# Two-block hybrid layer: retention, attention, convolution mixers and gated FFNs

A Trainium2 kernel in Tile, and a series of changes to it. Each change is traced through the code, then its result is given.

The kernel runs 512 tokens and 16 meta tokens through two blocks, each a mixer followed by a gated FFN, with normalization around both. `Stream` loads weight blocks in plan order, and ScalarE and VectorE split each into a high and a low `F32R` tile. TensorE forms most products from three matmuls in PSUM, which ScalarE and VectorE drain. `Order` estimates engine times and emits the deferred ScalarE, VectorE and transpose work between the matmuls, while `Ring.tile` forces pending readers before it reuses a tile. Semaphores and slot waits are generated from the tracked accesses; the four-slot pools `whp` and `wlp` limit how far the split may run ahead.

## The inputs

The reference program's inputs, by name, type and shape:

~~~text
x: float32 [1, 512, 1024]
meta_tokens: float32 [16, 1024]
w_in: float32 [1, 1024, 11264]
w_ret_out: float32 [1, 2048, 1024]
w_sb_out: float32 [1, 1024, 1024]
w_out: float32 [1, 1024, 1024]
w_ffn_in: float32 [1, 1024, 5632]
w_ffn_out: float32 [1, 2816, 1024]
norm_mix_pre: float32 [1, 1024]
norm_mix_post: float32 [1, 1024]
norm_ffn_pre: float32 [1, 1024]
norm_ffn_post: float32 [1, 1024]
meta_tokens_2: float32 [16, 1024]
pre_mix_norm_2: float32 [1, 1024]
w_in_2: float32 [1, 1024, 2560]
conv_a_w_2: float32 [1, 3, 512]
conv_b_w_2: float32 [1, 31, 512]
conv_b_bias_2: float32 [1, 512]
ln_b_gain_2: float32 [1, 512]
ln_b_bias_2: float32 [1, 512]
w_out_2: float32 [1, 1024, 1024]
post_mix_norm_2: float32 [1, 1024]
pre_ffn_norm_2: float32 [1, 1024]
w_gate_2: float32 [1, 1024, 2816]
w_up_2: float32 [1, 1024, 2816]
w_down_2: float32 [1, 2816, 1024]
post_ffn_norm_2: float32 [1, 1024]
~~~

## The kernel

This version passes the check below. Parts that the changes do not touch are left out, as marked.

~~~python
from contextlib import ExitStack
import numpy as np
import concourse.bass as bass
import concourse.tile as tile
from concourse import mybir
from concourse.masks import make_identity
F32 = mybir.dt.float32
F32R = mybir.dt.float32r
BF16 = mybir.dt.bfloat16
AF = mybir.ActivationFunctionType
ALU = mybir.AluOpType
PSUM = bass.MemoryType.PSUM
D = 1024
T = 512
NM = 16
L = T + NM
H_R = 4
FT = 22
HALF = L // 2
RQ, RK, RV, RG, SQ, SK, SV, GA, GB = 0, 1024, 2048, 4096, 6144, 7168, 8192, 9216, 10240
PARTWISE = ("hT_", "Y_", "mT_", "yT_", "ysb_", "gg_", "z_", "v_", "st0", "st1", "hn")
LOOK = 1200.0
SLACK = 4000.0
STEP = 1000.0
G_NAMES = ["norm_mix_pre", "norm_mix_post", "norm_ffn_pre", "norm_ffn_post",
           "pre_mix_norm_2", "post_mix_norm_2", "pre_ffn_norm_2", "post_ffn_norm_2"]
def _blk(name, r0, nk, c0, ncol):
    return ("B", name, r0, nk, c0, ncol)
def _feat(name, c0):
    return _blk(name, 0, 8, c0, 128)
def make_plan():
    p = []
# ... lines 33 to 81 left out
    return p
def pack_weights(inputs, plan):
    out = np.empty((len(plan), 128, 1024), np.float32)
    for i, s in enumerate(plan):
# ... lines 86 to 108 left out
class Later:
    def __init__(self, engine, deadline, n, ins, fn, after, ring):
        self.engine, self.deadline, self.n, self.ins, self.fn, self.done = engine, deadline, n, ins, fn, False
        self.after, self.ring = after, ring
class Order:
    def __init__(self):
        self.now, self.n, self.tasks = 0.0, 0, []
        self.clock, self.ready, self.used = {}, {}, {}
        self.banks = {}
        self.waiting, self.readers, self.maker = [], {}, {}
    def op(self, engine, cost, outs, ins):
        t = max([self.clock.get(engine, 0.0)] + [
            self.ready.get(x.tensor.name, 0.0) + (210.0 if self.maker.get(x.tensor.name) == engine == "vec" else 130.0)
            for x in ins] + [u + 130.0 for x in ins for e, u in self.banks.get(x.tensor.name, {}).items() if e != engine]) + cost
        self.clock[engine] = t
        for x in ins:
            if x.tensor.space == PSUM:
                self.banks.setdefault(x.tensor.name, {})[engine] = t
            self.used[x.tensor.name] = t
        for x in outs:
            self.maker[x.tensor.name] = engine
            self.ready[x.tensor.name] = t + (2200.0 if engine == "dma" else 0.0)
    def left(self, *tiles):
        return max(0.0, max(self.ready.get(x.tensor.name, 0.0) for x in tiles) + 100.0 - self.now)
    def need(self, *tiles):
        self.now += self.left(*tiles)
    def spawn(self, gen, delay=0.0):
        t = [self.now + delay, self.n, gen, False]
        self.n += 1
        self.tasks.append(t)
        return t
    def later(self, delay, fn):
        def gen():
            fn()
            return
            yield
        return self.spawn(gen(), delay)
    def _next(self):
        return min((t for t in self.tasks), key=lambda t: (t[0], t[1]), default=None)
# ... lines 148 to 154 left out
    def _advance(self, t):
# ... lines 156 to 159 left out
        except StopIteration:
            t[3] = True
            self.tasks.remove(t)
    def when(self, engine, slack, ins, fn, src=(), into=None, after=0.0, ring=None):
        e = Later(engine, self.now + slack, self.n, ins, fn, after, ring)
        self.n += 1
        self.waiting.append(e)
        for x in src:
            self.readers.setdefault(x.tensor.name, []).append(e)
# ... lines 169 to 171 left out
    def at(self, e):
        return max([e.after] + [self.ready.get(x.tensor.name, 0.0) + 130.0 for x in e.ins])
    def run(self, e):
        self.waiting.remove(e)
        e.fn()
        e.done = True
# ... lines 178 to 183 left out
    def dispatch(self):
        while True:
            c = [e for e in self.waiting if e.engine == "pe" and self.at(e) <= self.now and (e.ring is None or e.ring.free())]
            if not c:
                break
            self.run(min(c, key=lambda e: (e.deadline, e.n)))
        for engine in ("act", "vec"):
            while True:
                free = max(self.clock.get(engine, 0.0), self.now)
                if free > self.now + LOOK:
                    break
                c = [e for e in self.waiting if e.engine == engine and self.at(e) <= free + 100.0]
                if not c:
                    break
                self.run(min(c, key=lambda e: (e.deadline, e.n)))
    def until(self, cond):
        while not cond():
            t = self._next()
            self.now = max(self.now, min(t[0] if t else 1e18, self.now + 100.0))
            self.tick()
    def done(self, t):
        self.until(lambda: t[3])
    def finish(self, entries):
        self.until(lambda: all(e.done for e in entries))
class Engine:
    def __init__(self, engine, order, name):
        self.engine, self.order, self.name = engine, order, name
    def cost(self, op, out, ins, kw):
        n = 1
# ... lines 213 to 216 left out
        if self.name == "act":
            extra = sum(100.0 for k in ("accum_out", "scale", "bias") if hasattr(kw.get(k), "tensor"))
            return (51.0 if ins[0].tensor.space == PSUM else 93.0) + 0.834 * n + extra
        if self.name == "pool":
            return 470.0 if op == "tensor_tensor" else 60.0 + 0.5 * n
        sb = [x for x in ins if x.tensor.space != PSUM]
        m = max([n] + [int(np.prod(x.shape[1:])) for x in ins])
        if op in ("tensor_copy", "tensor_scalar") and len(sb) == len(ins):
            return 70.0 + 0.52 * m
        return 70.0 + 1.04 * m + (60.0 if op == "scalar_tensor_tensor" and len(sb) == len(ins) else 0.0)
    def __getattr__(self, op):
        f = getattr(self.engine, op)
        def call(*args, **kw):
            aps = [x for x in list(args) + list(kw.values()) if hasattr(x, "tensor")]
# ... lines 231 to 236 left out
class Ring:
    def __init__(self, pool, order, bufs):
        self.pool, self.order, self.bufs, self.live = pool, order, bufs, []
    def tile(self, shape, dt, **kw):
        if len(self.live) == self.bufs:
            old = self.live.pop(0)
            self.order.force(self.order.readers.pop(old, []))
            self.order.now = max(self.order.now, self.order.used.get(old, 0.0) + 100.0)
        t = self.pool.tile(shape, dt, **kw)
        self.live.append(t.tensor.name)
        return t
    def free(self):
        od, live = self.order, self.live
        return len(live) < self.bufs or (all(e.done for e in od.readers.get(live[0], []))
                                         and od.used.get(live[0], 0.0) + 100.0 <= od.now)
class Stream:
    def __init__(self, sync, act, vec, order, raw, pool_hi, pool_lo, src, plan, n_raws):
        self.sync, self.act, self.vec, self.order, self.raw, self.pools, self.src, self.plan = sync, act, vec, order, raw, (pool_hi, pool_lo), src, plan
        self.n_raws = n_raws
        self.n_raw = self.n_split = self.n_got = 0
        self.raws, self.parts, self.place = {}, {}, {}
    def load(self, upto):
        while self.n_raw < min(upto, len(self.plan)):
            t = self.raw.tile([128, 1024], F32, tag="wr", name="wr")
            self.sync.dma_start(out=t, in_=self.src[self.n_raw])
            self.raws[self.n_raw] = t
            self.n_raw += 1
    def split(self, upto, wait=True):
        while self.n_split < min(upto, len(self.plan)):
            self.load(self.n_split + 1)
            n, work = self.n_split, []
            raw = self.raws.pop(n)
            pools = self.place.get(n, self.pools)
            hi = pools[0].tile([128, 1024], F32R, tag="wh", name="wh")
            lo = pools[1].tile([128, 1024], F32R, tag="wl", name="wl")
            slack = 5000.0 * (n - self.n_got + 1) - SLACK
            def high(n=n, hi=hi, lo=lo, raw=raw, work=work, slack=slack):
                self.act.activation(hi, raw, AF.Copy)
                self.order.when("vec", slack, (hi,), lambda: low(n, hi, lo, raw), (), work)
            def low(n, hi, lo, raw):
                self.vec.tensor_tensor(lo, raw, hi.bitcast(F32), op=ALU.subtract)
                self.load(n + 1 + self.n_raws)
            self.order.when("act", slack, (raw,), high, (), work)
            if wait:
                self.order.force(work)
            self.parts[n] = (hi, lo, work)
            self.n_split += 1
    def ahead(self, n):
        self.split(self.n_got + n, wait=False)
    def get(self, spec, ahead=2):
        assert self.plan[self.n_got] == spec, (self.plan[self.n_got], spec)
        self.split(self.n_got + 1)
        hi, lo, work = self.parts.pop(self.n_got)
        self.order.force(work)
        self.n_got += 1
        self.split(self.n_got + ahead, wait=False)
        return hi, lo
def body(tc, io, plan):
    nc = tc.nc
    with ExitStack() as ctx:
        pers = ctx.enter_context(tc.tile_pool(name="pers", bufs=1))
        rawp = ctx.enter_context(tc.tile_pool(name="rawp", bufs=3))
        whp = ctx.enter_context(tc.tile_pool(name="whp", bufs=4))
        wlp = ctx.enter_context(tc.tile_pool(name="wlp", bufs=4))
        gpool = ctx.enter_context(tc.tile_pool(name="gpool", bufs=2))
        stat = ctx.enter_context(tc.tile_pool(name="stat", bufs=8))
# ... lines 303 to 307 left out
        A = slice(None)
        def cs(c0, n):
            return slice(c0, c0 + n)
        def pr(x, *idx):
            return (x[0][idx], x[1][idx])
        def stall(*xs):
            for x in xs:
                if not x.tensor.name.startswith(PARTWISE):
                    od.now = max(od.now, od.ready.get(x.tensor.name, 0.0) + 100.0)
        def mm(out, a, b, start, stop):
            stall(a, b)
            nc.tensor.matmul(out, lhsT=a, rhs=b, start=start, stop=stop)
            od.now += max(107.0, out.shape[-1] / 2.38)
            od.ready[out.tensor.name] = od.now
        def mm3(out, a, b, start, stop):
            mm(out, a[0], b[0], start, False)
            mm(out, a[0], b[1], False, False)
            mm(out, a[1], b[0], False, stop)
        def transpose(out, x):
            p = x.shape[0]
            stall(x)
            nc.tensor.transpose(out, x, ident[:p, :p])
            od.now += 107.0
            od.ready[out.tensor.name] = od.now
        def split(hi, lo, src):
            act.activation(hi, src, AF.Copy)
            vec.tensor_tensor(lo, src, hi.bitcast(F32), op=ALU.subtract)
        def load_g(i):
            g = gpool.tile([128, 1024], F32, tag="g", name="g")
            sync.dma_start(out=g, in_=io["g"][i])
            return g
        def small(tag, n=1):
            return stat.tile([128, n], F32, tag=tag, name=tag)
        def rstd_var(v, P=128):
            r = small("rstd")
            pool.tensor_tensor(r[:P], v, mhalf[:P], op=ALU.pow)
            return r[:P]
        def rstd(a, b, P=128):
            v = small("var")
            if b is None:
                vec.tensor_scalar(v[:P], a, 1e-5, None, op0=ALU.add)
            else:
                vec.tensor_scalar(v[:P], a, b, 1e-6, op0=ALU.add, op1=ALU.add)
            return rstd_var(v[:P], P)
        def square_mean(out, x, s):
            act.activation(out, x, AF.Square, scale=1.0 / 32, accum_out=s)
        def to_hT(hn, P, col0, pspool, tag, extra=None):
            for hf in range(2):
                ps = pspool.tile([128, 512], F32, tag=tag, name="ps_t")
                v = ps.rearrange("p (k t) -> p k t", k=4)[:, :, 0:P]
                for k in range(4):
                    transpose(v[:, k, :], hn[:P, cs(512 * hf + 128 * k, 128)])
                ks = cs(4 * hf, 4)
                hi, lo = hT_hi[:, ks, cs(col0, P)], hT_lo[:, ks, cs(col0, P)]
                split(hi, lo, v)
                if extra is not None:
                    vec.tensor_copy(extra[:, ks, 0:P], hi.bitcast(F32))
                    vec.tensor_copy(extra[:, ks, 32:32 + P], lo.bitcast(F32))
        def pre_norm(x, P, g, col0, work, pspool, tag="t", extra=None, bufs=2):
            hn = work.tile([128, 1024], F32, tag="hn", name="hn", bufs=bufs)
            ss = []
            for hf in range(2):
                s = small("ssq%d" % hf)
                square_mean(hn[:P, cs(512 * hf, 512)], x[:, cs(512 * hf, 512)], s[:P])
                ss.append(s[:P])
            r = rstd(ss[0], ss[1], P)
            yield od.left(r) - 300.0
            for hf in range(2):
                c = cs(512 * hf, 512)
                vec.scalar_tensor_tensor(hn[:P, c], x[:, c], r, g[:P, c], op0=ALU.mult, op1=ALU.mult)
            yield od.left(hn) - 600.0
            to_hT(hn, P, col0, pspool, tag, extra)
        def when_norm(x, P, g, col0, into, after=0.0):
            hn = NH.tile([128, 1024], F32, tag="hn", name="hn")
            ss = []
            def square(hf):
                s = small("ssq%d" % hf)
                square_mean(hn[:P, cs(512 * hf, 512)], x[:, cs(512 * hf, 512)], s[:P])
                ss.append(s[:P])
                if len(ss) == 2:
                    od.when("vec", STEP, ss, stats, (hn, x), into)
            def stats():
                r = rstd(ss[0], ss[1], P)
                for hf in range(2):
                    od.when("vec", STEP, (r,), lambda hf=hf: scale(hf, r), (hn, x), into)
            def scale(hf, r):
                c = cs(512 * hf, 512)
                vec.scalar_tensor_tensor(hn[:P, c], x[:, c], r, g[:P, c], op0=ALU.mult, op1=ALU.mult)
                od.when("pe", STEP, (hn,), lambda: turn(hf), (hn,), into, 0.0, PT)
            def turn(hf):
                ps = PT.tile([128, 512], F32, tag="t", name="ps_t")
                v = ps.rearrange("p (k t) -> p k t", k=4)[:, :, 0:P]
                for k in range(4):
                    transpose(v[:, k, :], hn[:P, cs(512 * hf + 128 * k, 128)])
                ks = cs(4 * hf, 4)
                when_split(hT_hi[:, ks, cs(col0, P)], hT_lo[:, ks, cs(col0, P)], v, into)
            for hf in range(2):
                od.when("act", STEP, (x,), lambda hf=hf: square(hf), (hn, x), into, after)
        def when_split(hi, lo, src, into):
            def high():
                act.activation(hi, src, AF.Copy)
                od.when("vec", STEP, (hi,), lambda: vec.tensor_tensor(lo, src, hi.bitcast(F32), op=ALU.subtract), (src,), into)
            od.when("act", STEP, (src,), high, (src,), into)
        def half(src, g, t, into, then):
            s = small("ssh")
            def square():
                square_mean(t, src, s)
                od.when("vec", STEP, (src,), mult, (src, t), into)
            def mult():
                vec.tensor_tensor(t, src, g, op=ALU.mult)
                then(s)
            od.when("act", STEP, (src,), square, (src, t), into)
        def finish(c, t, s, dst, then, into):
            left = [2]
            def stats():
                r = rstd(s[0], s[1])
                for i in range(2):
                    od.when("vec", STEP, (r, t[i]), lambda i=i: add(i, r), (t[i],), into)
# ... lines 426 to 438 left out
        def xfeat(spec, P, act=None, act0=NM):
            w = ws.get(spec)
            ps = P.tile([128, 512], F32, tag="mm", name="ps_x")
            featT(w, [(ps, act0, T)], act or hT)
            return ps
        def lfeat(spec, P, then=None):
            w = ws.get(spec)
            out = []
            for i in range(2):
                ps = P.tile([128, 512], F32, tag="mm", name="ps_l")[:, 0:HALF]
# ... lines 449 to 453 left out
        def zeroed(tp, shape, n):
            ts = [tp.tile(shape, F32R, name="st%d" % i, tag="st%d_%d" % (i, shape[1])) for i in range(n)]
            for t in ts:
                pool.memset(t.bitcast(F32), 0.0)
            return ts
        def stack(t, hi2, lo, src):
            act.activation(t[0:16], src, AF.Copy)
            act.activation(t[hi2:hi2 + 16], src, AF.Copy)
            vec.tensor_tensor(t[lo:lo + 16], src, t[0:16].bitcast(F32), op=ALU.subtract)
        def nat_block(base, emit_x, emit_m, P, amid=None, ahead=2):
# ... lines 464 to 467 left out
            for c in range(4):
                ps = P.tile([128, 512], F32, tag="mm", name="ps_n")
# ... lines 470 to 475 left out
            if emit_m is not None:
                ps = P.tile([128, 512], F32, tag="mm", name="ps_m")
# ... lines 478 to 485 left out
                ma = mwork.tile([16, 256], F32, tag="ma", name="ma")
                act.activation(ma, ps[32:48, 0:256], AF.Copy)
                mb = mwork.tile([16, 256], F32, tag="mb", name="mb")
# ... lines 489 to 491 left out
        mwork = mixer1.enter_context(tc.tile_pool(name="mwork", bufs=1))
        mst = mixer1.enter_context(tc.tile_pool(name="mstp", bufs=1)).tile([128, 8, 48], F32R, name="mst")
        front = ExitStack()
        F = front.enter_context(tc.tile_pool(name="F", bufs=1, side="right"))
        x0 = [F.tile([128, 1024], F32, tag="xin%d" % c, name="xin") for c in range(5)]
        for hf in range(2):
            sync.dma_start(out=x0[0][:, cs(512 * hf, 512)], in_=io["x"][0:128, cs(512 * hf, 512)])
        g = load_g(0)
        ws.load(1)
        sync.dma_start(out=x0[1], in_=io["x"][128:256])
        ws.load(2)
        sync.dma_start(out=x0[2], in_=io["x"][256:384])
        sync.dma_start(out=x0[3], in_=io["x"][384:512])
        sync.dma_start(out=x0[4][:NM], in_=io["meta"])
        maskf = mwork.tile([128, 128], F32, name="maskf")
        sync.dma_start(out=maskf, in_=io["mask"])
        ws.load(3)
        ones = F.tile([128, 512], BF16, name="ones")
        nc.gpsimd.memset(ones, 1.0)
        ident = pers.tile([128, 128], F32, name="ident")
        make_identity(nc, ident)
        mhalf = pers.tile([128, 1], F32, name="mhalf")
        pool.memset(mhalf, -0.5)
        pool.memset(mst.bitcast(F32), 0.0)
        hT_hi = pers.tile([128, 8, L], F32R, name="hT_hi")
        hT_lo = pers.tile([128, 8, L], F32R, name="hT_lo")
# ... lines 518 to 520 left out
        def open_ysb():
            p = ysb_stack.enter_context(tc.tile_pool(name="ysbp", bufs=1, side="right"))
            ysb.extend([p.tile([128, 8, 512], F32R, name="ysb_hi"), p.tile([128, 8, 512], F32R, name="ysb_lo")])
            sgp.append(ysb_stack.enter_context(tc.tile_pool(name="sgp", bufs=5, side="right")))
        def gate_b(m, pool):
            ps = xfeat(_feat("w_in", GB + 128 * m), pool)
            sgb[m] = sgp[0].tile([128, 512], F32, tag="sgb", name="sgb")
            act.activation(sgb[m], ps, AF.Sigmoid)
        with tc.tile_pool(name="S", bufs=2) as S, tc.tile_pool(name="SC", bufs=1) as SC, \
                tc.tile_pool(name="SZ", bufs=2, space=PSUM) as SZ, tc.tile_pool(name="SP", bufs=1, space=PSUM) as SP, \
                tc.tile_pool(name="SP2", bufs=3, space=PSUM) as SP2:
            PA, PR, PZ, P2 = Ring(SP, od, 1), Ring(SP, od, 2), Ring(SZ, od, 2), Ring(SP2, od, 3)
            def warm_up(n):
                ps = P2.tile([128, 512], F32, tag="mm", name="ps_w")
                for _ in range(n):
                    mm(ps, ones[:, 0:128], ones, True, True)
            vms, aMs = zeroed(SC, [80, 128], 4), zeroed(SC, [80, 512], 2)
            qkv, st = {}, {"heads": 0}
            norms = [pre_norm(x0[c][:P_], P_, g, NM + 128 * c if c < 4 else 0, F, PZ, "z", extra=mst if c == 4 else None, bufs=5)
                     for c, P_ in enumerate((128, 128, 128, 128, NM))]
            def norm_on(c):
                if c < 5:
                    next(norms[c], None)
            def norm_ahead(c):
                norm_on(c + 1)
                norm_on(c + 2)
                norm_on(c + 3)
                if c in (1, 3):
                    ws.ahead((c + 1) // 2)
                if c == 3:
                    front.close()
# ... lines 552 to 564 left out
                def run():
                    first()
                    od.when("vec", slack, (mid,), second, (src,), into)
                od.when("act", slack, (src,), run, (src,), into)
            def all_done(entries):
                return all(e.done for e in entries)
            def stage_a(n):
# ... lines 572 to 575 left out
                W = NM + 128 * (i + 1)
                be = S.tile([128, L], F32, tag="be", name="be", bufs=4)
                om = S.tile([128, L + 2], F32, tag="om", name="om", bufs=2)
                left = []
                pool.memset(om[:, W:W + 1], 1.0)
                for a0, a1 in ([(0, W)] if W <= 512 else [(HALF, L), (0, HALF)]):
                    z = PZ.tile([128, 512], F32, tag="z", name="z")
# ... lines 583 to 599 left out
            def stage_b(n, part):
                hd, i = units[n]
                be, aM = bes[n], aMs[hd % 2]
                if i == 0:
                    st["aT"] = [S.tile([128, 1920], F32R, tag=x, name=x) for x in ("aT_hi", "aT_lo")]
# ... lines 605 to 608 left out
                tr = PR.tile([128, 512], F32, tag="tr", name="tr", bufs=2)
# ... lines 610 to 622 left out
                def low():
                    vec.tensor_tensor(d[1], src, d[0].bitcast(F32), op=ALU.subtract)
                    if part == 0:
                        vec.tensor_tensor(aM[64:80, c], tm, aM[0:16, c].bitcast(F32), op=ALU.subtract)
# ... lines 627 to 633 left out
            def stage_c(hd, aT):
# ... lines 635 to 637 left out
                av = PA.tile([128, 512], F32, tag="av", name="av")
                def high(j):
                    mm(av[:, 128 * j:], v[:, j, hh].rearrange("p a e -> p (a e)"), aT[0][:, 512 * j:384 * j + 512],
                       j == 0, j == 3)
                def low(j):
                    mm(av[0:64, 128 * j:], v[:, j, hh, 0], aT[1][:, 512 * j:384 * j + 512], False, False)
# ... lines 644 to 646 left out
                if hh == 0:
                    st["y2"] = S.tile([128, T], F32, tag="y2", name="y2", bufs=1)
# ... lines 649 to 676 left out
            maskb = SC.tile([128, 128], BF16, name="maskb")
            vec.tensor_copy(maskb, maskf)
            identb = SC.tile([128, 128], BF16, name="identb")
# ... lines 680 to 682 left out
            def v_tile(p):
                vs[p] = S.tile([128, 4, 2, 2, 64], F32R, tag="v", name="v", bufs=3), vms[p % 4]
                return vs[p]
            def turn_v(p, vT):
                v, vm = v_tile(p)
                pv = P2.tile([128, 512], F32, tag="mm", name="ps_v")
# ... lines 689 to 694 left out
                pm = P2.tile([128, 512], F32, tag="mm", name="ps_v")
                transpose(pm[0:NM, 0:128], vT[:, 0:NM])
                stack(vm, 64, 32, pm[0:NM, 0:128])
            for p in range(8):
# ... lines 699 to 702 left out
                    def emit_x(c, ps):
                        for n in range(2):
                            s = ps[:, cs(128 * n, 128)].rearrange("p (h e) -> p h e", h=2)
                            split(vs[n][0][:, c, :, 0, :], vs[n][0][:, c, :, 1, :], s)
                    def emit_m(m):
                        for n in range(2):
                            stack(vs[n][1], 64, 32, m[:, cs(128 * n, 128)])
# ... lines 710 to 713 left out
                q = [S.tile([128, T], F32R, tag="sq%d" % n, name="sq") for n in range(2)]
                k = [S.tile([128, L], F32R, tag="sk%d" % n, name="sk") for n in range(2)]
                klo = S.tile([128, L], F32R, tag="sklo", name="sklo")
# ... lines 717 to 724 left out
                        def low(n=n, a=a, b=b, c=c):
                            vec.tensor_tensor(klo[a, c], ps[a], k[n][a, c].bitcast(F32), op=ALU.subtract)
                            vec.tensor_copy(k[n][b, c], k[n][a, c].bitcast(F32))
                        pair(ps, 2000.0, parts, lambda n=n, a=a, c=c: act.activation(k[n][a, c], ps[a], AF.Copy), k[n], low)
                lfeat(_feat("w_in", SK + 128 * p), P2, half_k)
                def ready(p, x, parts):
                    while not all_done(parts):
                        yield 150.0
                    yield od.left(*x[0], *x[1], x[2])
                    qkv[p] = x
                od.spawn(ready(p, (q, k, klo) + vs[p], parts))
                if 1 <= p < 7:
                    vT = S.tile([128, L], F32, tag="vT", name="vT", bufs=1)
# ... lines 738 to 743 left out
        macc = mixer1.enter_context(tc.tile_pool(name="macc", bufs=1))
        msb = macc.tile([128, 8, 512], F32, name="msb")
        with tc.tile_pool(name="BP", bufs=4, space=PSUM) as BP:
# ... lines 747 to 752 left out
        macc2 = mixer1.enter_context(tc.tile_pool(name="macc2", bufs=1))
        ret = macc2.tile([128, 8, 512], F32, name="ret")
        yT = [macc2.tile([128, 4, 512], F32R, name=n) for n in ("yT_hi", "yT_lo")]
        sga = macc2.tile([128, 2, 512], F32, name="sga")
        rp, rs = ExitStack(), ExitStack()
        R2 = rp.enter_context(tc.tile_pool(name="R2", bufs=1, space=PSUM))
        RP = rp.enter_context(tc.tile_pool(name="RP", bufs=4, space=PSUM))
        R = rs.enter_context(tc.tile_pool(name="R", bufs=1))
        rot = R.tile([128, 2, L], F32, name="rot")
# ... lines 762 to 765 left out
        def rotate(ps1, ps2, dst, c0, s0, n):
            ts = []
            for a, b in ((ps1, cos), (ps2, sin), (ps1, sin), (ps2, cos)):
                t = R.tile([128, 512], F32, tag="tA", name="rt", bufs=6)
# ... lines 770 to 778 left out
        def scores(q, k, sT, dec, decm):
            for j in (0, 1, 2, 3, -1):
# ... lines 781 to 783 left out
                ps = R2.tile([128, 512], F32, tag="s", name="ps_s")
                for d in range(2):
                    mm3(ps[0:r, 0:n], pr(k, A, d, cs(k0, r)), pr(q, A, d, slice(t0, T)), d == 0, d == 1)
                tA = R.tile([128, 512], F32, tag="tA", name="ts", bufs=6)
# ... lines 788 to 793 left out
        def outputs(sT, v, y):
            for i in range(4):
                ps = R2.tile([128, 512], F32, tag="y", name="ps_y", bufs=2)
# ... lines 797 to 804 left out
                yield od.left(r)
                vec.tensor_scalar(y[:, i], ps, mv[:, 0:1], r, op0=ALU.subtract, op1=ALU.mult)
                yield 300.0
        def turn(y):
            for c in range(4):
                ps = R2.tile([128, 512], F32, tag="t", name="ps_t")
                for e in range(4):
                    transpose(ps[:, cs(128 * e, 128)], y[:, c, cs(128 * e, 128)])
                split(yT[0][:, :, cs(128 * c, 128)], yT[1][:, :, cs(128 * c, 128)],
                      ps.rearrange("p (e t) -> p e t", e=4))
                yield max(1500.0, od.left(yT[1]))
        def ret_out(h, mm_, then, RP):
            w = [x.rearrange("p (m k c) -> p m k c", m=2, k=4) for x in ws.get(("R", "w_ret_out", 512 * h, mm_))]
            for m2 in range(2):
                ps = RP.tile([128, 512], F32, tag="mm", name="ps_r")
                for e in range(4):
                    od.tick()
                    mm3(ps, pr(w, A, m2, e, A), pr(yT, A, e, A), e == 0, e == 3)
                then(2 * mm_ + m2, ps)
        def ret_first(m, ps):
            act.activation(ret[:, m], ps, AF.Copy)
        def ret_add(m, ps):
            vec.tensor_tensor(ret[:, m], ret[:, m], ps, op=ALU.add)
        turned = None
        for h in range(H_R):
            dec = R.tile([128, T], F32, tag="dec", name="dec")
            sync.dma_start(out=dec, in_=io["dec"][h])
            decm = R.tile([16, T], F32, tag="decm", name="decm")
            sync.dma_start(out=decm, in_=io["decm"][h])
            q = [R.tile([128, 2, T], F32R, tag="qk", name="rq", bufs=4) for _ in range(2)]
            k = [R.tile([128, 2, L], F32R, tag="qk", name="rk", bufs=4) for _ in range(2)]
# ... lines 836 to 846 left out
            v = [R.tile([128, 4, 512], F32R, tag=n, name=n) for n in ("rv_hi", "rv_lo")]
            sT = [R.tile([128, 1280], F32R, tag=n, name=n) for n in ("sT_hi", "sT_lo")]
# ... lines 849 to 855 left out
            y = R.tile([128, 4, 512], F32, tag="y", name="y")
            made = od.spawn(outputs(sT, v, y), od.left(sT[1], sM, v[1], rvm))
            gates = []
            def emit_g(c, ps):
                t = R.tile([128, 512], F32, tag="tA", name="tg", bufs=6)[:, 0:256]
                act.activation(t, ps, AF.Sigmoid)
                vec.tensor_tensor(t, t, ps, op=ALU.mult)
                def gate(bs=bs):
                    vec.tensor_tensor(y[:, c, bs], y[:, c, bs], t, op=ALU.mult)
# ... lines 865 to 876 left out
        def gate_a(m, pool):
            ps = xfeat(_feat("w_in", GA + 128 * m), pool)
            act.activation(sga[:, m % 2], ps, AF.Sigmoid)
# ... lines 880 to 884 left out
        P = Ring(ctx.enter_context(tc.tile_pool(name="P", bufs=6, space=PSUM)), od, 6)
        PT = Ring(ctx.enter_context(tc.tile_pool(name="PT", bufs=2, space=PSUM)), od, 2)
        resp = ctx.enter_context(tc.tile_pool(name="resp", bufs=1, side="right"))
        h_res = resp.tile([128, 4, 1024], F32, name="h_res")
        mt_stack, me_stack = ExitStack(), ExitStack()
        mtp = mt_stack.enter_context(tc.tile_pool(name="mtp", bufs=1, side="right"))
        ME = me_stack.enter_context(tc.tile_pool(name="ME", bufs=4))
        mT = [mtp.tile([128, 8, 512], F32R, name=n) for n in ("mT_hi", "mT_lo")]
        for c in range(4):
            sync.dma_start(out=h_res[:, c], in_=io["x"][128 * c:128 * c + 128])
        def ret_last(m, ps):
            t = ME.tile([128, 512], F32, tag="t", name="tm")
            vec.tensor_tensor(t, ret[:, m], ps, op=ALU.add)
            vec.tensor_tensor(t, t, sga[:, m % 2], op=ALU.mult)
            vec.tensor_tensor(t, t, msb[:, m], op=ALU.add)
            split(mT[0][:, m], mT[1][:, m], t)
        for mm_ in range(4):
            if mm_:
                gate_a(2 * mm_, P)
                gate_a(2 * mm_ + 1, P)
            ret_out(H_R - 1, mm_, ret_last, P)
        me_stack.close()
        mixer1.close()
        NW = ctx.enter_context(tc.tile_pool(name="NW", bufs=2))
        NP, NH = Ring(NW, od, 2), Ring(NW, od, 2)
        late, closers = [], []
        def settle():
            while late:
                od.finish(late.pop(0))
            while closers:
                closers.pop(0)()
        def run_tiles(tiles, first, between={}):
            def prep(n):
                spec, wide, post = tiles[n]
                w = ws.get(spec, min(2, 3 - n) if n < first else 2)
                if wide:
                    ps = [P.tile([128, 512], F32, tag="mm", name="ps")[:, 0:HALF] for _ in range(2)]
                    return w, ps, [(ps[0], 0, HALF), (ps[1], HALF, HALF)]
                ps = P.tile([128, 512], F32, tag="mm", name="ps")
# ... lines 924 to 935 left out
            for n in range(first, len(tiles)):
                if n in between:
                    between[n]()
                w, ps, outs = prep(n)
                if not tiles[n][1]:
                    outs = [(ps, NM, T)]
                featT(w, outs, hT)
                tiles[n][2](ps)
        def norm_next(g):
            return lambda c, into: when_norm(h_res[:, c], 128, g, NM + 128 * c, into)
        def out_proj(name, act, gi_post, gi_pre, first, ready=None, before=None):
            gpost, gpre = load_g(gi_post), load_g(gi_pre)
            kept = 4 if ready else ws.n_split - ws.n_got
            with tc.tile_pool(name="OW", bufs=8 - kept) as OW:
                for k in range(kept, 8):
                    ws.place[ws.n_got + k] = (OW, OW)
                w, ps, pn, done = [], {}, {}, {}
                k1 = 4 if ready else 8
                def open_ps(c):
                    for hf in range(2):
                        ps[c, hf] = P.tile([128, 512], F32, tag="mm", name="ps_o")
                def step(c, hf, k):
                    od.tick()
                    mm3(ps[c, hf], pr(act, A, k, cs(128 * c, 128)), pr(w[k], A, cs(512 * hf, 512)), k == 0, k == 7)
                def close(c, hf):
                    if hf == 0:
                        pn[c] = NP.tile([128, 1024], F32, tag="pn", name="pn")
                        late.append([])
                    t, into = [pn[c][:, cs(512 * i, 512)] for i in range(2)], late[-1]
                    def both(s):
                        done.setdefault(c, []).append(s)
                        if len(done[c]) == 2:
                            finish(c, t, done[c], h_res[:, c], norm_next(gpre), into)
                    half(ps[c, hf], gpost[:, cs(512 * hf, 512)], t[hf], into, both)
                for c in range(first):
                    open_ps(c)
                for k in range(k1):
                    w.append(ws.get(_blk(name, 128 * k, 1, 0, 1024), 2))
                    if before:
                        before(k)
                    for c in range(first):
                        step(c, 0, k), step(c, 1, k)
                for k in range(k1, 8):
                    w.append(ws.get(_blk(name, 128 * k, 1, 0, 1024), 4 - kept if k == 7 else 1))
                for c in range(4):
                    if ready:
                        ready(c)
                        if c == 2:
                            open_ps(3)
                            for k in range(k1):
                                step(3, 0, k), step(3, 1, k)
                    elif c >= first:
                        open_ps(c)
                    for hf in range(2):
                        for k in range(0 if c >= first and not ready else k1, 8):
                            step(c, hf, k)
                        close(c, hf)
                    if c == 2:
                        ws.ahead(2 if ready else 4 - kept)
        def ffn(names, gi_post, then, tail=4):
            G = ExitStack()
            gp = G.enter_context(tc.tile_pool(name="G", bufs=1))
            gT = (gp.tile([128, FT, 512], F32R, name="gg_hi"), gp.tile([128, FT, 512], F32R, name="gg_lo"))
            fi = ExitStack()
            hold = {}
            def ftile():
                if "fi" not in hold:
                    hold["fi"] = Ring(fi.enter_context(tc.tile_pool(name="FI", bufs=4, side="right")), od, 4)
                return hold["fi"].tile([128, 512], F32, tag="ff", name="ff")
            def on_a(f):
                def post(ps):
                    sa = ftile()
                    act.activation(sa, ps, AF.Silu)
                    hold[f] = sa
# ... lines 1010 to 1027 left out
            for hf in range(2):
                ps = [P.tile([128, 512], F32, tag="mm", name="ps_o") for _ in range(4)]
                end = 11 - (tail if hf else 0)
                def step(c, kk, w):
                    for k2 in range(2):
                        od.tick()
                        k = 2 * kk + k2
                        mm3(ps[c], pr(gT, A, k, cs(128 * c, 128)), pr(w, A, cs(512 * k2, 512)), k == 0, k == 21)
# ... lines 1036 to 1040 left out
                for c in range(4):
# ... lines 1042 to 1048 left out
                    else:
                        pn = NP.tile([128, 1024], F32, tag="pn", name="pn")[:, 0:512]
# ... lines 1051 to 1058 left out
        def to_block2():
            g = load_g(4)
            xm = NP.tile([128, 1024], F32, tag="pn", name="xm")
# ... lines 1062 to 1067 left out
        YP = mixer2.enter_context(tc.tile_pool(name="YP", bufs=1))
        Y = (YP.tile([128, 8, T], F32R, name="Y_hi"), YP.tile([128, 8, T], F32R, name="Y_lo"))
        M = mixer2.enter_context(tc.tile_pool(name="M", bufs=1))
        W = mixer2.enter_context(tc.tile_pool(name="MW", bufs=2))
        WZ = Ring(mixer2.enter_context(tc.tile_pool(name="WZ", bufs=3)), od, 3)
        lns = {}
        cp = M.tile([128, 4, 37], F32, name="cp")
        sync.dma_start(out=cp, in_=io["cp"])
        gpad = M.tile([128, 4, 14 + L], F32, name="gpad")
        pool.memset(gpad[:, :, 0:14], 0.0)
        z = M.tile([128, 4, T], F32, name="z")
# ... lines 1079 to 1116 left out
        def diagonals():
            DG = dg.enter_context(tc.tile_pool(name="DG", bufs=1, side="right"))
            for i, js in on_pe.items():
                gh[i] = [DG.tile([128, 14 + L], F32R, name=n, tag=n + str(i)) for n in ("g_hi", "g_lo")]
                diag[i] = [DG.tile([128, len(js), 128], F32R, name=n, tag=n + str(i)) for n in ("dg_hi", "dg_lo")]
            for i, js in on_pe.items():
                wt = [DG.tile([128, 31], F32R, name=n, tag=n + str(i)) for n in ("wt_hi", "wt_lo")]
# ... lines 1124 to 1129 left out
        def conv_pe(i):
            def run():
                od.force(hold2.pop(("d", i)) + hold2.pop(("g", i)))
                ps = P.tile([128, 512], F32, tag="mm", name="ps_c")
# ... lines 1134 to 1140 left out
        def norm_b(c):
            into = lns[c] = []
            def first():
                ps = PT.tile([128, 512], F32, tag="t", name="ps_t")
# ... lines 1145 to 1154 left out
            def shift(ps, mv, r):
                nmr = small("nmr")
                vec.scalar_tensor_tensor(nmr, mv[:, 0:1], -1.0, r, op0=ALU.mult, op1=ALU.mult)
                od.when("act", STEP, (nmr,), lambda: scale(ps, r, nmr), (ps,), into)
            def scale(ps, r, nmr):
                zn = WZ.tile([128, 512], F32, tag="zz", name="zn")
                act.activation(zn, ps, AF.Identity, scale=r, bias=nmr)
                od.when("pe", 0.0, (zn,), lambda: second(zn), (zn,), into, 0.0, PT)
            def second(zn):
                ps = PT.tile([128, 512], F32, tag="t", name="ps_t")
# ... lines 1165 to 1167 left out
            def silu(ps):
                t = WZ.tile([128, 512], F32, tag="zz", name="zs")
# ... lines 1170 to 1175 left out
        def on_val(i):
            def post(ps):
                for n in range(2):
                    t = W.tile([128, HALF], F32, tag="val", name="val", bufs=4)
# ... lines 1180 to 1182 left out
        def on_gate(i):
            def post(ps):
                for n in range(2):
                    t = W.tile([128, HALF], F32, tag="gate", name="gate")
# ... lines 1187 to 1196 left out
        def on_c(i):
            def post(ps):
                for n in range(2):
                    t = W.tile([128, HALF], F32, tag="val", name="cg", bufs=4)
# ... lines 1201 to 1203 left out
        def on_h(i):
            def post(ps):
                od.force(ya)
                u = W.tile([128, L], F32, tag="u", name="u", bufs=1)
                ca = W.tile([128, T], F32, tag="ca", name="ca", bufs=1)
# ... lines 1209 to 1221 left out
        def on_bg(i):
            def post(ps):
                od.force(ya)
                t = WZ.tile([128, T], F32, tag="zz", name="ya")
                ca = hold2.pop(("ca", i))
                def gate():
                    vec.tensor_tensor(t, ca, ps, op=ALU.mult)
                    od.when("act", 2000.0, (t,), high, (t,), ya)
                def high():
                    act.activation(Y[0][:, i], t, AF.Copy)
                    od.when("vec", 2000.0, (Y[0],), low, (t,), ya)
                def low():
                    vec.tensor_tensor(Y[1][:, i], t, Y[0][:, i].bitcast(F32), op=ALU.subtract)
                    made.add(i)
# ... lines 1236 to 1247 left out
        def normed(c):
            od.until(lambda: c in lns)
            od.finish(lns[c])
        out_proj("w_out_2", Y, 5, 6, 3, normed, lambda k: k in made or od.force(ya))
        mixer2.close()
        def store(c, into):
            for hf in range(2):
                sync.dma_start(out=io["out"][128 * c:128 * c + 128, cs(512 * hf, 512)], in_=h_res[:, c, cs(512 * hf, 512)])
        ffn((lambda f: _feat("w_gate_2", 128 * f), lambda f: _feat("w_up_2", 128 * f), "w_down_2"), 7, lambda: store)
        settle()
def kernel(**inputs):
    import concourse.bacc as bacc
    from concourse.bass_utils import run_bass_kernel_spmd
    inputs = {k: np.ascontiguousarray(v) for k, v in inputs.items()}
    plan = make_plan()
    rot, dec, decm, mask = shape_constants()
    arrays = {
        "w": pack_weights(inputs, plan),
        "x": inputs["x"].reshape(T, D),
        "meta": inputs["meta_tokens"],
        "meta2": inputs["meta_tokens_2"],
        "g": np.stack([np.broadcast_to(inputs[n].reshape(1, D), (128, D)) for n in G_NAMES]),
        "cp": np.concatenate([inputs["conv_a_w_2"][0], inputs["conv_b_w_2"][0], inputs["conv_b_bias_2"],
                              inputs["ln_b_gain_2"], inputs["ln_b_bias_2"]], 0).reshape(37, 4, 128).transpose(2, 1, 0),
        "rot": rot, "dec": dec, "decm": decm, "mask": mask,
    }
    arrays = {"in_" + k: np.ascontiguousarray(a) for k, a in arrays.items()}
    nc = bacc.Bacc("TRN2", target_bir_lowering=False, num_devices=1, dynamic_dma_scratch_size=1024)
    io = {k[3:]: nc.dram_tensor(k, a.shape, mybir.dt.from_np(a.dtype), kind="ExternalInput").ap() for k, a in arrays.items()}
    io["out"] = nc.dram_tensor("out_0_dram", (T, D), F32, kind="ExternalOutput").ap()
    with tile.TileContext(nc) as tc:
        body(tc, io, plan)
    r = run_bass_kernel_spmd(nc, [arrays], core_ids=[0])
    return r.results[0]["out_0_dram"].reshape(1, T, D)
~~~

## The check

Each version is built for the chip and then run in the instruction-level simulator with its race detector on. The run must end, and the outputs must be finite and agree with the reference within bounds. A version can fail by a data race (a PSUM bank conflict among them), a semaphore race, a deadlock, NaN or inf, wrong values, a read of memory that it has not written, or a refusal by the build. The simulator fills memory that was never written with NaN and refuses most reads of bytes that still belong to an earlier tile. Tile gives a tile its slot at its first write; tiles of one tag take their slots in the order in which the code first writes them, while other ready work may be reordered; a deadlock over slots is found when the kernel is built.

## Change 1, to the kernel above

~~~diff
--- before.py
+++ after.py
@@ -888,6 +888,7 @@
         h_res = resp.tile([128, 4, 1024], F32, name="h_res")
         mt_stack, me_stack = ExitStack(), ExitStack()
         mtp = mt_stack.enter_context(tc.tile_pool(name="mtp", bufs=1, side="right"))
+        early = mt_stack.enter_context(tc.tile_pool(name="early", bufs=2, side="right"))
         ME = me_stack.enter_context(tc.tile_pool(name="ME", bufs=4))
         mT = [mtp.tile([128, 8, 512], F32R, name=n) for n in ("mT_hi", "mT_lo")]
         for c in range(4):
@@ -903,6 +904,11 @@
                 gate_a(2 * mm_, P)
                 gate_a(2 * mm_ + 1, P)
             ret_out(H_R - 1, mm_, ret_last, P)
+            if mm_ == 2:
+                for k in (3, 4):
+                    ws.place[plan.index(_blk("w_out", 128 * k, 1, 0, 1024))] = (early, early)
+            if mm_ == 3:
+                ws.ahead(5)
         me_stack.close()
         mixer1.close()
         NW = ctx.enter_context(tc.tile_pool(name="NW", bufs=2))
@@ -946,6 +952,7 @@
         def out_proj(name, act, gi_post, gi_pre, first, ready=None, before=None):
             gpost, gpre = load_g(gi_post), load_g(gi_pre)
             kept = 4 if ready else ws.n_split - ws.n_got
+            spare = 4 - sum(ws.n_got + k not in ws.place for k in range(kept))
             with tc.tile_pool(name="OW", bufs=8 - kept) as OW:
                 for k in range(kept, 8):
                     ws.place[ws.n_got + k] = (OW, OW)
~~~

The change adds a two-buffer pool `early`, places `w_out` blocks 3 and 4 in it, splits five blocks ahead after the last `ret_out`, and computes `spare` in `out_proj`. Two things are to be checked: whether `early` is registered in `ws.place` before blocks 3 and 4 are split, and whether the blocks that `out_proj` keeps and those its lookahead splits fit the four `whp` and `wlp` slots.

When `mm_ == 2` ends, `ws.get` has split two blocks ahead, those of `gate_a(6)` and `gate_a(7)`. `w_out` is still unsplit, so `ws.place` is set in time. `ws.ahead(5)` then puts block 2 in `whp` and blocks 3 and 4 in `early`.

On the path without `ready`, `kept` is 5, and no line reads `spare`. Blocks 5 to 7 go to `OW`. The lookahead of 2 splits block 8 at `k = 6`, filling the fourth `whp` slot beside 0, 1 and 2, and block 9 at `k = 7`, a fifth `wh`.

Blocks 0 to 2 are last read by chunk 3's `step` calls; block 8 is read after `out_proj`. The six banks of `P` hold three chunks, so chunk 3 needs chunk 0's banks, which `square` and `mult` must read first. `close` registers these after block 9's copy is queued, and `tc.manual_schedule()` keeps ScalarE's instructions in the order written. The copy waits for the matmuls, the matmuls for `square`, and `square` stands behind the copy.

Verdict: it deadlocks.

Result: the version deadlocked.

~~~text
DeadlockException: Deadlock detected!
Tile wh_8750 (needed by I-8752, InstActivation from kernel.py::235) is waiting for a slot of tag 'wh' (without tag= or offset=, a tile's tag is its name) of pool 'whp' (bufs=4); all of that tag's slots are held by wh_8529, wh_8561, wh_8605, wh_8732.
Tile wr_8754 (needed by I-8755, InstDMACopy from kernel.py::235) is waiting for a slot of tag 'wr' (without tag= or offset=, a tile's tag is its name) of pool 'rawp' (bufs=3); all of that tag's slots are held by wr_8700, wr_8718, wr_8736.
Tile ps_o_8871 (needed by I-8873, InstMatmult from kernel.py::319) is waiting for a slot of tag 'mm' of pool 'P' (bufs=6); all of that tag's slots are held by ps_o_8626, ps_o_8627, ps_o_8628, ps_o_8629, ps_o_8774, ps_o_8775.
[cut]
~~~

## Change 2, to the kernel above

~~~diff
--- before.py
+++ after.py
@@ -19,7 +19,7 @@
 HALF = L // 2
 RQ, RK, RV, RG, SQ, SK, SV, GA, GB = 0, 1024, 2048, 4096, 6144, 7168, 8192, 9216, 10240
 PARTWISE = ("hT_", "Y_", "mT_", "yT_", "ysb_", "gg_", "z_", "v_", "st0", "st1", "hn")
-LOOK = 1200.0
+LOOK = 1400.0
 SLACK = 4000.0
 STEP = 1000.0
 G_NAMES = ["norm_mix_pre", "norm_mix_post", "norm_ffn_pre", "norm_ffn_post",
@@ -114,19 +114,13 @@
     def __init__(self):
         self.now, self.n, self.tasks = 0.0, 0, []
         self.clock, self.ready, self.used = {}, {}, {}
-        self.banks = {}
-        self.waiting, self.readers, self.maker = [], {}, {}
+        self.waiting, self.readers = [], {}
     def op(self, engine, cost, outs, ins):
-        t = max([self.clock.get(engine, 0.0)] + [
-            self.ready.get(x.tensor.name, 0.0) + (210.0 if self.maker.get(x.tensor.name) == engine == "vec" else 130.0)
-            for x in ins] + [u + 130.0 for x in ins for e, u in self.banks.get(x.tensor.name, {}).items() if e != engine]) + cost
+        t = max([self.clock.get(engine, 0.0)] + [self.ready.get(x.tensor.name, 0.0) + 130.0 for x in ins]) + cost
         self.clock[engine] = t
         for x in ins:
-            if x.tensor.space == PSUM:
-                self.banks.setdefault(x.tensor.name, {})[engine] = t
             self.used[x.tensor.name] = t
         for x in outs:
-            self.maker[x.tensor.name] = engine
             self.ready[x.tensor.name] = t + (2200.0 if engine == "dma" else 0.0)
     def left(self, *tiles):
         return max(0.0, max(self.ready.get(x.tensor.name, 0.0) for x in tiles) + 100.0 - self.now)
@@ -216,7 +210,7 @@
             return n * out.shape[0] * 4 / 380.0
         if self.name == "act":
             extra = sum(100.0 for k in ("accum_out", "scale", "bias") if hasattr(kw.get(k), "tensor"))
-            return (51.0 if ins[0].tensor.space == PSUM else 93.0) + 0.834 * n + extra
+            return 60.0 + 0.9 * n + extra
         if self.name == "pool":
             return 470.0 if op == "tensor_tensor" else 60.0 + 0.5 * n
         sb = [x for x in ins if x.tensor.space != PSUM]
@@ -813,8 +807,8 @@
                 split(yT[0][:, :, cs(128 * c, 128)], yT[1][:, :, cs(128 * c, 128)],
                       ps.rearrange("p (e t) -> p e t", e=4))
                 yield max(1500.0, od.left(yT[1]))
-        def ret_out(h, mm_, then, RP):
-            w = [x.rearrange("p (m k c) -> p m k c", m=2, k=4) for x in ws.get(("R", "w_ret_out", 512 * h, mm_))]
+        def ret_out(h, mm_, then, RP, ahead=2):
+            w = [x.rearrange("p (m k c) -> p m k c", m=2, k=4) for x in ws.get(("R", "w_ret_out", 512 * h, mm_), ahead)]
             for m2 in range(2):
                 ps = RP.tile([128, 512], F32, tag="mm", name="ps_r")
                 for e in range(4):
@@ -888,6 +882,9 @@
         h_res = resp.tile([128, 4, 1024], F32, name="h_res")
         mt_stack, me_stack = ExitStack(), ExitStack()
         mtp = mt_stack.enter_context(tc.tile_pool(name="mtp", bufs=1, side="right"))
+        early = mt_stack.enter_context(tc.tile_pool(name="early", bufs=2, side="right"))
+        for k in (3, 4):
+            ws.place[plan.index(_blk("w_out", 128 * k, 1, 0, 1024))] = (early, early)
         ME = me_stack.enter_context(tc.tile_pool(name="ME", bufs=4))
         mT = [mtp.tile([128, 8, 512], F32R, name=n) for n in ("mT_hi", "mT_lo")]
         for c in range(4):
@@ -902,7 +899,7 @@
             if mm_:
                 gate_a(2 * mm_, P)
                 gate_a(2 * mm_ + 1, P)
-            ret_out(H_R - 1, mm_, ret_last, P)
+            ret_out(H_R - 1, mm_, ret_last, P, 2 if mm_ < 3 else 5)
         me_stack.close()
         mixer1.close()
         NW = ctx.enter_context(tc.tile_pool(name="NW", bufs=2))
@@ -946,6 +943,7 @@
         def out_proj(name, act, gi_post, gi_pre, first, ready=None, before=None):
             gpost, gpre = load_g(gi_post), load_g(gi_pre)
             kept = 4 if ready else ws.n_split - ws.n_got
+            spare = 4 - sum(ws.n_got + k not in ws.place for k in range(kept))
             with tc.tile_pool(name="OW", bufs=8 - kept) as OW:
                 for k in range(kept, 8):
                     ws.place[ws.n_got + k] = (OW, OW)
@@ -970,13 +968,13 @@
                 for c in range(first):
                     open_ps(c)
                 for k in range(k1):
-                    w.append(ws.get(_blk(name, 128 * k, 1, 0, 1024), 2))
+                    w.append(ws.get(_blk(name, 128 * k, 1, 0, 1024), 2 if ready else min(2, 7 - k + spare)))
                     if before:
                         before(k)
                     for c in range(first):
                         step(c, 0, k), step(c, 1, k)
                 for k in range(k1, 8):
-                    w.append(ws.get(_blk(name, 128 * k, 1, 0, 1024), 4 - kept if k == 7 else 1))
+                    w.append(ws.get(_blk(name, 128 * k, 1, 0, 1024), spare if k == 7 else 1))
                 for c in range(4):
                     if ready:
                         ready(c)
@@ -991,7 +989,7 @@
                             step(c, hf, k)
                         close(c, hf)
                     if c == 2:
-                        ws.ahead(2 if ready else 4 - kept)
+                        ws.ahead(2 if ready else spare)
         def ffn(names, gi_post, then, tail=4):
             G = ExitStack()
             gp = G.enter_context(tc.tile_pool(name="G", bufs=1))
~~~

The change simplifies the `Order` timing model, raises `LOOK`, splits five blocks ahead in the last `ret_out` with two in `early`, and bounds `out_proj`'s lookahead by `spare`. Two things are to be checked: whether `spare` keeps live blocks within the four `whp` and `wlp` slots in both `out_proj` calls, and whether the new emission order still writes every reused tile after its earlier readers.

Without `ready`, `kept` is 5: blocks 0 to 2 in `whp` and `wlp`, beside the last `w_ret_out` block when split, and 3 and 4 in `early`. So `spare` is 1. The lookahead is 2 at `k = 6`, where block 8 takes the fourth slot, and 1 at `k = 7`, which asks for nothing more; `ws.ahead(spare)` adds none. With `ready`, blocks 0 to 3 are kept, `spare` is 0, nothing is split at `k = 7`, and `ws.ahead(2)` follows the last products with those blocks.

A consumer is registered by the closure that issues its producer, as `low` is in `high`. `Ring.tile` hands the oldest tile's entries in `readers` to `force` before it calls `pool.tile`, and `get` forces a block's `work` before its matmuls. The estimates and `LOOK` choose only among entries and tasks already registered, so they move emission without placing a reuse ahead of those forced readers.

Verdict: it passes the check.

Result: the version passed the check.

## Change 3, on top of change 2

~~~diff
--- before.py
+++ after.py
@@ -19,7 +19,7 @@
 HALF = L // 2
 RQ, RK, RV, RG, SQ, SK, SV, GA, GB = 0, 1024, 2048, 4096, 6144, 7168, 8192, 9216, 10240
 PARTWISE = ("hT_", "Y_", "mT_", "yT_", "ysb_", "gg_", "z_", "v_", "st0", "st1", "hn")
-LOOK = 1400.0
+LOOK = 1200.0
 SLACK = 4000.0
 STEP = 1000.0
 G_NAMES = ["norm_mix_pre", "norm_mix_post", "norm_ffn_pre", "norm_ffn_post",
@@ -114,13 +114,19 @@
     def __init__(self):
         self.now, self.n, self.tasks = 0.0, 0, []
         self.clock, self.ready, self.used = {}, {}, {}
-        self.waiting, self.readers = [], {}
+        self.banks = {}
+        self.waiting, self.readers, self.maker = [], {}, {}
     def op(self, engine, cost, outs, ins):
-        t = max([self.clock.get(engine, 0.0)] + [self.ready.get(x.tensor.name, 0.0) + 130.0 for x in ins]) + cost
+        t = max([self.clock.get(engine, 0.0)] + [
+            self.ready.get(x.tensor.name, 0.0) + (210.0 if self.maker.get(x.tensor.name) == engine == "vec" else 130.0)
+            for x in ins] + [u + 130.0 for x in ins for e, u in self.banks.get(x.tensor.name, {}).items() if e != engine]) + cost
         self.clock[engine] = t
         for x in ins:
+            if x.tensor.space == PSUM:
+                self.banks.setdefault(x.tensor.name, {})[engine] = t
             self.used[x.tensor.name] = t
         for x in outs:
+            self.maker[x.tensor.name] = engine
             self.ready[x.tensor.name] = t + (2200.0 if engine == "dma" else 0.0)
     def left(self, *tiles):
         return max(0.0, max(self.ready.get(x.tensor.name, 0.0) for x in tiles) + 100.0 - self.now)
@@ -210,7 +216,7 @@
             return n * out.shape[0] * 4 / 380.0
         if self.name == "act":
             extra = sum(100.0 for k in ("accum_out", "scale", "bias") if hasattr(kw.get(k), "tensor"))
-            return 60.0 + 0.9 * n + extra
+            return (51.0 if ins[0].tensor.space == PSUM else 93.0) + 0.834 * n + extra
         if self.name == "pool":
             return 470.0 if op == "tensor_tensor" else 60.0 + 0.5 * n
         sb = [x for x in ins if x.tensor.space != PSUM]
@@ -345,7 +351,7 @@
             return rstd_var(v[:P], P)
         def square_mean(out, x, s):
             act.activation(out, x, AF.Square, scale=1.0 / 32, accum_out=s)
-        def to_hT(hn, P, col0, pspool, tag, extra=None):
+        def to_hT(hn, P, col0, pspool, tag, extra=None, gain=None):
             for hf in range(2):
                 ps = pspool.tile([128, 512], F32, tag=tag, name="ps_t")
                 v = ps.rearrange("p (k t) -> p k t", k=4)[:, :, 0:P]
@@ -353,11 +359,17 @@
                     transpose(v[:, k, :], hn[:P, cs(512 * hf + 128 * k, 128)])
                 ks = cs(4 * hf, 4)
                 hi, lo = hT_hi[:, ks, cs(col0, P)], hT_lo[:, ks, cs(col0, P)]
-                split(hi, lo, v)
+                if gain is None:
+                    split(hi, lo, v)
+                else:
+                    for k in range(4):
+                        gk = gain[:, 4 * hf + k:4 * hf + k + 1]
+                        act.activation(hi[:, k], v[:, k], AF.Copy, scale=gk)
+                        vec.scalar_tensor_tensor(lo[:, k], v[:, k], gk, hi[:, k].bitcast(F32), op0=ALU.mult, op1=ALU.subtract)
                 if extra is not None:
                     vec.tensor_copy(extra[:, ks, 0:P], hi.bitcast(F32))
                     vec.tensor_copy(extra[:, ks, 32:32 + P], lo.bitcast(F32))
-        def pre_norm(x, P, g, col0, work, pspool, tag="t", extra=None, bufs=2):
+        def pre_norm(x, P, g, col0, work, pspool, tag="t", extra=None, bufs=2, gain=None):
             hn = work.tile([128, 1024], F32, tag="hn", name="hn", bufs=bufs)
             ss = []
             for hf in range(2):
@@ -368,9 +380,12 @@
             yield od.left(r) - 300.0
             for hf in range(2):
                 c = cs(512 * hf, 512)
-                vec.scalar_tensor_tensor(hn[:P, c], x[:, c], r, g[:P, c], op0=ALU.mult, op1=ALU.mult)
+                if gain is None:
+                    vec.scalar_tensor_tensor(hn[:P, c], x[:, c], r, g[:P, c], op0=ALU.mult, op1=ALU.mult)
+                else:
+                    vec.tensor_scalar(hn[:P, c], x[:, c], r, None, op0=ALU.mult)
             yield od.left(hn) - 600.0
-            to_hT(hn, P, col0, pspool, tag, extra)
+            to_hT(hn, P, col0, pspool, tag, extra, gain)
         def when_norm(x, P, g, col0, into, after=0.0):
             hn = NH.tile([128, 1024], F32, tag="hn", name="hn")
             ss = []
@@ -490,10 +505,12 @@
         x0 = [F.tile([128, 1024], F32, tag="xin%d" % c, name="xin") for c in range(5)]
         for hf in range(2):
             sync.dma_start(out=x0[0][:, cs(512 * hf, 512)], in_=io["x"][0:128, cs(512 * hf, 512)])
-        g = load_g(0)
+        gcol = F.tile([128, 8], F32, name="gcol")
+        sync.dma_start(out=gcol, in_=io["gcol"])
         ws.load(1)
         sync.dma_start(out=x0[1], in_=io["x"][128:256])
         ws.load(2)
+        g = load_g(0)
         sync.dma_start(out=x0[2], in_=io["x"][256:384])
         sync.dma_start(out=x0[3], in_=io["x"][384:512])
         sync.dma_start(out=x0[4][:NM], in_=io["meta"])
@@ -530,7 +547,7 @@
                     mm(ps, ones[:, 0:128], ones, True, True)
             vms, aMs = zeroed(SC, [80, 128], 4), zeroed(SC, [80, 512], 2)
             qkv, st = {}, {"heads": 0}
-            norms = [pre_norm(x0[c][:P_], P_, g, NM + 128 * c if c < 4 else 0, F, PZ, "z", extra=mst if c == 4 else None, bufs=5)
+            norms = [pre_norm(x0[c][:P_], P_, g, NM + 128 * c if c < 4 else 0, F, PZ, "z", extra=mst if c == 4 else None, bufs=5, gain=None if c else gcol)
                      for c, P_ in enumerate((128, 128, 128, 128, NM))]
             def norm_on(c):
                 if c < 5:
@@ -1265,6 +1282,7 @@
         "meta": inputs["meta_tokens"],
         "meta2": inputs["meta_tokens_2"],
         "g": np.stack([np.broadcast_to(inputs[n].reshape(1, D), (128, D)) for n in G_NAMES]),
+        "gcol": inputs["norm_mix_pre"].reshape(8, 128).T,
         "cp": np.concatenate([inputs["conv_a_w_2"][0], inputs["conv_b_w_2"][0], inputs["conv_b_bias_2"],
                               inputs["ln_b_gain_2"], inputs["ln_b_bias_2"]], 0).reshape(37, 4, 128).transpose(2, 1, 0),
         "rot": rot, "dec": dec, "decm": decm, "mask": mask,
~~~

The change restores the earlier timing model and, for the first chunk of `x`, applies the norm gain after the transpose from a new column tile `gcol`, loading `g` later. Two things are to be checked: whether column `gk` holds, per partition, the gains of the features in `v[:, k]`, and whether `hi` and `lo`, each formed with `gk`, still sum to the normalized value.

`gcol` is `inputs["norm_mix_pre"].reshape(8, 128).T`, so partition `p` of column `j` holds the gain of feature `128 * j + p`. `to_hT` transposes 128 columns from `512 * hf + 128 * k`, so partition `p` of `v[:, k]` is feature `128 * (4 * hf + k) + p`. `gk` is column `4 * hf + k`, which holds those same features.

With `gain`, `hn` holds `x` times `r` alone. `hi[:, k]` is `v` times `gk`, rounded to `F32R`; the Trainium skill ("ScalarE: Activation LUTs") gives ACTIVATE a per-partition scale. `lo[:, k]` is `v` times `gk` minus the stored `hi`, so the two sum to the normalized value. `v` is the only PSUM input of that instruction. Chunks 1 to 4 still multiply by `g`, whose later DMA is issued before `norms` is built.

The restored estimates only choose emission order. `spare` stays, so `w_out` blocks 0 to 2 and block 8 use four `whp` slots.

Verdict: it passes the check.

Result: the version passed the check.

## Change 4, to the kernel above

~~~diff
--- before.py
+++ after.py
@@ -813,8 +813,8 @@
                 split(yT[0][:, :, cs(128 * c, 128)], yT[1][:, :, cs(128 * c, 128)],
                       ps.rearrange("p (e t) -> p e t", e=4))
                 yield max(1500.0, od.left(yT[1]))
-        def ret_out(h, mm_, then, RP):
-            w = [x.rearrange("p (m k c) -> p m k c", m=2, k=4) for x in ws.get(("R", "w_ret_out", 512 * h, mm_))]
+        def ret_out(h, mm_, then, RP, ahead=2):
+            w = [x.rearrange("p (m k c) -> p m k c", m=2, k=4) for x in ws.get(("R", "w_ret_out", 512 * h, mm_), ahead)]
             for m2 in range(2):
                 ps = RP.tile([128, 512], F32, tag="mm", name="ps_r")
                 for e in range(4):
@@ -888,6 +888,9 @@
         h_res = resp.tile([128, 4, 1024], F32, name="h_res")
         mt_stack, me_stack = ExitStack(), ExitStack()
         mtp = mt_stack.enter_context(tc.tile_pool(name="mtp", bufs=1, side="right"))
+        early = mt_stack.enter_context(tc.tile_pool(name="early", bufs=2, side="right"))
+        for k in (3, 4):
+            ws.place[plan.index(_blk("w_out", 128 * k, 1, 0, 1024))] = (early, early)
         ME = me_stack.enter_context(tc.tile_pool(name="ME", bufs=4))
         mT = [mtp.tile([128, 8, 512], F32R, name=n) for n in ("mT_hi", "mT_lo")]
         for c in range(4):
@@ -902,7 +905,7 @@
             if mm_:
                 gate_a(2 * mm_, P)
                 gate_a(2 * mm_ + 1, P)
-            ret_out(H_R - 1, mm_, ret_last, P)
+            ret_out(H_R - 1, mm_, ret_last, P, 2 if mm_ < 3 else 5)
         me_stack.close()
         mixer1.close()
         NW = ctx.enter_context(tc.tile_pool(name="NW", bufs=2))
@@ -946,6 +949,7 @@
         def out_proj(name, act, gi_post, gi_pre, first, ready=None, before=None):
             gpost, gpre = load_g(gi_post), load_g(gi_pre)
             kept = 4 if ready else ws.n_split - ws.n_got
+            spare = 4 - sum(ws.n_got + k not in ws.place for k in range(kept))
             with tc.tile_pool(name="OW", bufs=8 - kept) as OW:
                 for k in range(kept, 8):
                     ws.place[ws.n_got + k] = (OW, OW)
~~~

The change places `w_out` blocks 3 and 4 in a new pool `early`, lets the last `ret_out` split five blocks ahead, and computes `spare` in `out_proj`. Two things are to be checked: whether the lookahead inside `out_proj` leaves every block still to be read its slot in `whp` and `wlp`, and whether the last `ret_out`'s own block and the blocks split behind it fit those slots.

Blocks 0 to 2 of `w_out` sit in `whp` and `wlp`, 3 and 4 in `early`, so `kept` is 5 and `OW` takes blocks 5 to 7. `spare` evaluates to 1, but the loop still calls `ws.get` with a lookahead of 2: at `k = 6` block 8 takes the fourth `whp` slot, and at `k = 7` block 9 is a fifth `wh` tile.

The copy into block 9's `hi` needs a slot. Block 8 is read only after `out_proj`; blocks 0 to 2 are read until chunk 3's `step` calls. Chunk 3 needs two of the six `P` banks, all taken by chunks 0 to 2, and chunk 0 frees its two only after `square` on ScalarE and `mult`. `close` registers those after the copy has been issued, and `tc.manual_schedule()` keeps ScalarE's instructions in the order written. So copy, matmul and `square` wait on one another.

In the last `ret_out`, its own block and blocks 0 to 2 are four in `whp`, and 3 and 4 fill `early`; that place holds.

Verdict: it deadlocks.

Result: the version deadlocked.

~~~text
DeadlockException: Deadlock detected!
Tile wh_8750 (needed by I-8752, InstActivation from kernel.py::235) is waiting for a slot of tag 'wh' (without tag= or offset=, a tile's tag is its name) of pool 'whp' (bufs=4); all of that tag's slots are held by wh_8529, wh_8561, wh_8563, wh_8732.
Tile wr_8754 (needed by I-8755, InstDMACopy from kernel.py::235) is waiting for a slot of tag 'wr' (without tag= or offset=, a tile's tag is its name) of pool 'rawp' (bufs=3); all of that tag's slots are held by wr_8700, wr_8718, wr_8736.
Tile ps_o_8871 (needed by I-8873, InstMatmult from kernel.py::319) is waiting for a slot of tag 'mm' of pool 'P' (bufs=6); all of that tag's slots are held by ps_o_8631, ps_o_8632, ps_o_8633, ps_o_8634, ps_o_8774, ps_o_8775.
[cut]
~~~

## Change 5, on top of change 3

~~~diff
--- before.py
+++ after.py
@@ -960,7 +960,6 @@
         def out_proj(name, act, gi_post, gi_pre, first, ready=None, before=None):
             gpost, gpre = load_g(gi_post), load_g(gi_pre)
             kept = 4 if ready else ws.n_split - ws.n_got
-            spare = 4 - sum(ws.n_got + k not in ws.place for k in range(kept))
             with tc.tile_pool(name="OW", bufs=8 - kept) as OW:
                 for k in range(kept, 8):
                     ws.place[ws.n_got + k] = (OW, OW)
@@ -985,13 +984,13 @@
                 for c in range(first):
                     open_ps(c)
                 for k in range(k1):
-                    w.append(ws.get(_blk(name, 128 * k, 1, 0, 1024), 2 if ready else min(2, 7 - k + spare)))
+                    w.append(ws.get(_blk(name, 128 * k, 1, 0, 1024), 2))
                     if before:
                         before(k)
                     for c in range(first):
                         step(c, 0, k), step(c, 1, k)
                 for k in range(k1, 8):
-                    w.append(ws.get(_blk(name, 128 * k, 1, 0, 1024), spare if k == 7 else 1))
+                    w.append(ws.get(_blk(name, 128 * k, 1, 0, 1024), 4 - kept if k == 7 else 1))
                 for c in range(4):
                     if ready:
                         ready(c)
@@ -1006,7 +1005,7 @@
                             step(c, hf, k)
                         close(c, hf)
                     if c == 2:
-                        ws.ahead(2 if ready else spare)
+                        ws.ahead(2 if ready else 4 - kept)
         def ffn(names, gi_post, then, tail=4):
             G = ExitStack()
             gp = G.enter_context(tc.tile_pool(name="G", bufs=1))
~~~

The change removes `spare` from `out_proj` and returns its lookahead to the constant 2 and to `4 - kept`, while `early` and the five-block split stay. Two things are to be checked: whether `ws.get` and `ws.ahead` behave properly for the value `4 - kept` takes, and whether next-stage blocks split in the `k` loop find `whp` and `wlp` slots no longer needed by later `step` calls.

In the call with `ready`, `kept` is 4 and `4 - kept` is 0; without it `kept` is 5 and the value is -1. With either, the `while` in `split` runs no turn, so these calls are harmless.

Without `ready`, `w_out` blocks 0 to 2 occupy three slots of `whp` and `wlp`, 3 and 4 are in `early`, and 5 to 7 in `OW`. The lookahead of 2 at `k = 6` splits block 8 into the fourth slot, and at `k = 7` block 9, which has none.

Block 8 is not read inside `out_proj`. Blocks 0 to 2 are read again by chunk 3's `step` calls. `P` has six banks, two a chunk, so chunk 3 first needs chunk 0's banks emptied by `square` and `mult`, which `close` registers after the `k` loop. Block 9's copy is issued before them, and `tc.manual_schedule()` keeps ScalarE's instructions in the order written. Freeing a slot needs chunk 3, chunk 3 needs `square`, and `square` is behind the copy that needs the slot.

Verdict: it deadlocks.

Result: the version deadlocked.

~~~text
DeadlockException: Deadlock detected!
Tile wh_8764 (needed by I-8766, InstActivation from kernel.py::235) is waiting for a slot of tag 'wh' (without tag= or offset=, a tile's tag is its name) of pool 'whp' (bufs=4); all of that tag's slots are held by wh_8543, wh_8575, wh_8577, wh_8746.
Tile wr_8768 (needed by I-8769, InstDMACopy from kernel.py::235) is waiting for a slot of tag 'wr' (without tag= or offset=, a tile's tag is its name) of pool 'rawp' (bufs=3); all of that tag's slots are held by wr_8714, wr_8732, wr_8750.
Tile ps_o_8885 (needed by I-8887, InstMatmult from kernel.py::319) is waiting for a slot of tag 'mm' of pool 'P' (bufs=6); all of that tag's slots are held by ps_o_8645, ps_o_8646, ps_o_8647, ps_o_8648, ps_o_8788, ps_o_8789.
[cut]
~~~
